# A change to a kernel

A Trainium2 kernel in Tile. Each change is traced through the code before it is run; then its result is given, and at the end why.

## The inputs

From the reference program:

~~~python
D_MODEL = 1024
BATCH = 1
SEQ = 128
DEPTH = 2
DEC_BATCH = 1
DEC_SEQ = 1024
PAST_LEN = 128
GRID_W = 64
HEAD_DIM = 64
A_HEADS = 8
A_KV_HEADS = 2
A_GROUP = A_HEADS // A_KV_HEADS
B_HEADS = 4
WINDOW = 128
BLOCK = 128
N_BAND = -(-WINDOW // BLOCK)
ROPE_BASE = 10000.0
ATT_SIZES = [A_HEADS * HEAD_DIM, A_KV_HEADS * HEAD_DIM, A_KV_HEADS * HEAD_DIM,
             B_HEADS * 2 * HEAD_DIM, B_HEADS * 2 * HEAD_DIM, B_HEADS * 2 * HEAD_DIM]
ATT_IN = sum(ATT_SIZES)
ATT_OUT = A_HEADS * HEAD_DIM + B_HEADS * 2 * HEAD_DIM
D_RNN = 1280
RNN_BLOCKS = 10
RNN_BW = D_RNN // RNN_BLOCKS
CONV_W = 4
CONV_LEFT = (CONV_W - 1) // 2
RGLRU_C = 8.0
D_FF = 4 * D_MODEL
N_ATT = (DEPTH + 1) // 2
N_REC = DEPTH // 2
EPS = 1e-6
SCALE = HEAD_DIM ** -0.5
NEG = -1e30
kernel_name = 'hybrid_diffusion_prefix_step'
F32 = jnp.float32
~~~

The reference program's inputs, by name, type and shape:

~~~text
x_prompt: float32 [1, 128, 1024]
x_sample: float32 [1, 1024, 1024]
cache_a_k: float32 [1, 1, 128, 2, 64]
cache_a_v: float32 [1, 1, 128, 2, 64]
cache_b_k: float32 [1, 1, 128, 4, 128]
cache_b_v: float32 [1, 1, 128, 4, 128]
state_fwd: float32 [1, 1, 1280]
state_bwd: float32 [1, 1, 1280]
c: float32 [1, 1024]
c_ctx: float32 [1024]
norm1: float32 [2, 1024]
norm2: float32 [2, 1024]
w_ada: float32 [2, 1024, 6144]
b_ada: float32 [2, 6144]
w_mlp1: float32 [2, 1024, 4096]
w_mlp2: float32 [2, 4096, 1024]
att_w_in: float32 [1, 1024, 2304]
att_w_out: float32 [1, 1024, 1024]
att_sink: float32 [1, 8]
att_lam_qk: float32 [1, 4, 64]
att_subln: float32 [1, 128]
rec_w_in: float32 [1, 1024, 2560]
rec_conv_w: float32 [1, 4, 1280]
rec_conv_b: float32 [1, 1280]
rec_w_a: float32 [1, 2, 10, 128, 128]
rec_b_a: float32 [1, 2, 1280]
rec_w_x: float32 [1, 2, 10, 128, 128]
rec_b_x: float32 [1, 2, 1280]
rec_lam: float32 [1, 2, 1280]
rec_w_out: float32 [1, 1280, 1024]
final_norm: float32 [1024]
~~~

## The kernel

This version passes the check below. Parts that the changes do not touch are left out, as marked.

~~~python
from contextlib import ExitStack
import concourse.bass as bass
import concourse.tile as tile
from concourse import mybir
from concourse._compat import with_exitstack
F32 = mybir.dt.float32
F16 = mybir.dt.float16
BF16 = mybir.dt.bfloat16
I32 = mybir.dt.int32
AF = mybir.ActivationFunctionType
ALU = mybir.AluOpType
AX = mybir.AxisListType.X
PSUM = bass.MemoryType.PSUM
DRAM = bass.MemoryType.DRAM
P = 128
D = 1024
KD = D // P
LAT = 1024
CTX = 128
NT = LAT + CTX
KW = NT + CTX
# ... lines 22 to 25 left out
NRB = 10
DRNN = NRB * P
# ... lines 28 to 39 left out
STB = 6
# ... lines 41 to 47 left out
class Net:
# ... lines 49 to 56 left out
        self.ps = pool("acc", 1, space=PSUM).tile([P, 4096], F32, tag="ps", name="ps")
        self.turn = self.aturn = self.sturn = 0
        self.loads = self.nc.sync
# ... lines 60 to 91 left out
        self.nc.vector.tensor_reduce(t, src, axis=AX, op=ALU.max, apply_absolute_value=True)
# ... lines 93 to 96 left out
        ps = self.bank(0)[:, o:]
# ... lines 98 to 111 left out
    def split(self, hi, lo, src, s=None, eng=None):
# ... lines 113 to 121 left out
    def stage_buffer(self, i=None):
        pool, n = self.stg
        i = self.sturn = (self.sturn + 1 if i is None else i) % n
        return pool.tile([P, self.wsize], F32, tag=f"st{i}", name=f"st{i}")
    def stage(self, ap, kt, m, i=None):
        st = self.stage_buffer(i)
        v = st[:, :kt * m].rearrange("p (k m) -> p k m", k=kt)
        self.loads.dma_start(out=v, in_=ap)
# ... lines 130 to 165 left out
        ps = self.bank(0)
# ... lines 167 to 178 left out
        self.sc = self.ctile([P, KD, 32], "sc")
# ... lines 180 to 193 left out
        self.bada = (bt[:, 0:48], bt[:, 48:96])
        pn = self.rows_to_cols("pn", [tl(a["norm1"]), tl(a["norm2"])], rp, "pn")
        self.norm = {(1, 0): pn[:, 0:8], (1, 1): pn[:, 8:16], (2, 0): pn[:, 16:24], (2, 1): pn[:, 24:32]}
        self.mod = [self.ctile([P, 48, 2], f"mod{l}") for l in range(2)]
# ... lines 198 to 249 left out
    def norm_params(self, l, which):
# ... lines 251 to 257 left out
        A, B = AB[:, 0], AB[:, 1]
# ... lines 259 to 273 left out
    def norm_chunk(self, X, c, rst, A, B, tmp, pooled=POOLED):
# ... lines 275 to 308 left out
    def normed(self, X, rst, np_, tmp, keep=False):
        def after(c):
            if c == 0:
                self.h, self.u = self.new_h(0), {}
            self.h_chunk(self.h, c)
            A, B = (np_[0] if isinstance(np_, list) else np_)[:2]
            self.u[c] = self.norm_chunk(X, c, rst, A, B, tmp[c] if keep else tmp, () if keep else POOLED)
        return after
    def finish_chunk(self, X, sq, rst, c, m, tmp, i=None):
# ... lines 318 to 322 left out
        if i == 0:
            nc.scalar.activation(q, X[:, m, a:b], AF.Square)
        else:
            t = tmp()[:, :n]
            nc.scalar.activation(t, X[:, m, a:b], AF.Square)
            eng = nc.vector if i >= 6 and c != 1 else nc.gpsimd
            eng.tensor_tensor(q, q, t, op=ALU.add)
        if i == KD - 1:
            ps = self.bank()
            bl = BLKS[c]
            for i, blk in enumerate(bl):
# ... lines 334 to 338 left out
    def residual(self, X, plan, xin, sq, rst, tmp, ahead, after):
        nc = self.nc
        def evac(ps, m, gc, c):
            a, b = CH[c]
            s = STREAM[c]
            nc.vector.scalar_tensor_tensor(X[:, m, a:b], ps[:, a:b], gc[:, s:s + 1], xin(m)[:, a:b], op0=ALU.mult, op1=ALU.add)
        def evac_all(ps, m, gc):
            x = xin(m)
            for s, (a, b) in zip(STREAM, CH) if isinstance(x, Cols) else enumerate(SEG):
                nc.vector.scalar_tensor_tensor(X[:, m, a:b], ps[:, a:b], gc[:, s:s + 1], xin(m)[:, a:b], op0=ALU.mult, op1=ALU.add)
# ... lines 349 to 354 left out
        for n in range(full):
# ... lines 356 to 358 left out
            if n == AH:
                ahead()
# ... lines 361 to 363 left out
            for c in range(3):
                self.finish_chunk(X, sq, rst, c, m, tmp)
        tail = [ent(n) for n in range(full, len(plan))]
        pss = [self.acct() for _ in tail]
        for c in range(3):
            for ps, (m, ws, hs, gc) in zip(pss, tail):
                self.gemm(ps, ws, hs, chunks=CH[c:c + 1])
                evac(ps, m, gc, c)
                self.finish_chunk(X, sq, rst, c, m, tmp)
            if c:
                after(c - 1)
        after(2)
    def mlp_first(self, l):
        w = self.first = Quad(self, self.a["w_mlp1"][l][:, 0:256].rearrange("(k p) m -> p k m", p=P), True)
        w.load()
        w.at = self.sturn
# ... lines 380 to 386 stand in the diff
        A, B, z, gate = np_
        NP = DFF // 256
        y = self.sm.tile([P, NP, 5], F32, tag="my", name="my", bufs=1)
        Ws, gcs, G, F, BT = {}, {}, {}, {}, {}
        pp = self.bank(1)[:, :2 * P]
        ends = [0, 0, 0]
        def load(it):
            kind, i, c = it
            if kind == "U":
                w = Quad(self, w1[:, 256 * i:256 * i + 256].rearrange("(k p) m -> p k m", p=P), True)
            else:
                w = Quad(self, w2[512 * i:512 * i + 512, 512 * c:512 * c + 512].rearrange("(k p) m -> p k m", p=P), False)
            Ws[it] = w
            w.load(seq.index(it) + 1 + first)
        def bits(it):
            kind, i, c = it
            w = Ws[it]
            if it != seq[0]:
# ... lines 405 to 414 left out
        def product(ps, ws, hs, first=True, last=True):
            n = len(ws)
            for k in range(n):
                for i, (a, b) in enumerate(((0, 0), (0, 1), (1, 0))):
                    nc.tensor.matmul(ps, ws[k][a], hs[k][b], start=first and k == 0 and i == 0, stop=last and k == n - 1 and i == 2,
                                     skip_group_check=not (first and last))
# ... lines 421 to 423 left out
        def block(w, j, H, tiles, out):
# ... lines 425 to 428 left out
            def p1():
                st["a"] = acc()
                product(st["a"], w.block(0, 0, 0, j), H["B11"], last=False)
                st["x"] = tiles("x")
                nc.scalar.activation(st["x"], st["a"], AF.Copy)
            def p2():
                product(st["a"], w.block(0, 0, 1, j), H["B21"], False)
                out(0, 0, st["a"])
            def prompt():
                for o in range(2):
                    product(pp[:, o * P:(o + 1) * P], w.block(0, o, 0, j) + w.block(0, o, 1, j), H["prompt"])
                out(None, 2, pp)
            def p6():
                st["b"] = acc()
                product(st["b"], w.block(1, 0, 0, j), H["T2"])
                st["y"] = add(tiles("y"), "b", "x")
            def p5():
                st["d"] = acc()
                product(st["d"], w.block(1, 1, 1, j), H["T1"])
# ... lines 448 to 480 left out
        def up(p):
            w = Ws["U", p, 0]
            f = F[p] = {}
            sc = y[:, p, 1:2]
# ... lines 485 to 529 left out
        def down(i, c):
            w, gc = Ws["D", i, c], gcs[i, c]
            pairs = G[2 * i], G[2 * i + 1]
            H = {n: [g[n] for g in pairs] for n in ("B11", "B21", "B22", "T1", "T2", "T3", "T4")}
            H["prompt"] = [g["prompt"][k] for k in range(2) for g in pairs]
            last = i == NP // 2 - 1
            def outs(j):
                def out(o, cc, t):
                    for o_ in range(2) if o is None else (o,):
                        m = 2 * j + o_
                        X_ = X[:, 4 * c + m, slice(*CH[cc])]
                        t_ = t[:, o_ * P:(o_ + 1) * P] if o is None else t
                        v.scalar_tensor_tensor(X_, t_, gc[:, m, STREAM[cc]:STREAM[cc] + 1], X_, op0=ALU.mult, op1=ALU.add)
                        if last:
                            finish(cc, 4 * c + m, ends[cc])
                            ends[cc] += 1
                return out
            def tiles(n, j=0):
                if n in ("22", "21"):
                    n = "t" if (n == "21") == (last and c == 1) else n
                return None if len(n) == 2 else R(("d" if j == 0 else "e") + n)
            if last and c:
                b = [block(w, j, H, lambda n, j=j: tiles(n, j), outs(j)) for j in range(2)]
                for j in range(2):
                    yield from (b[j][n] for n in ("1", "p", "2", "6", "7_", "4"))
                for n in ("5_", "3_"):
                    for j in range(2):
                        yield b[j][n]
                for cc in (0, 2, 1):
                    after(cc)
            else:
                for j in range(2):
                    b = block(w, j, H, tiles, outs(j))
                    yield from (b[n] for n in ORDER)
        def spread():
            h, u = self.h, self.u
            part = lambda k, c: tuple(t[:, slice(*CH[c])] for t in h[k])
            K4 = range(KD // 2)
# ... lines 568 to 570 left out
            BT["prompt"] = [part(k, 2) for k in range(KD)]
            dB = self.sm.tile([P, KD // 2], F32, tag="dB", name="dB", bufs=2)
# ... lines 573 to 575 left out
            for k in K4:
# ... lines 577 to 579 left out
                for n, t, b in (("T2", u22, B[:, 4 + k, 0:1]), ("T1", u11, None), ("T3", u12, dB[:, k:k + 1]), ("T4", u21, None)):
                    if n == "T1":
                        r = self.hk.tile([P, 2, 512], F16, tag=f"hk{k}_1", name=f"hk{k}_1")
                        hi, lo = r[:, 0], r[:, 1]
                    else:
                        hi, lo = f16(f"{n}_{k}")
                    BT[n].append((hi, lo))
# ... lines 587 to 589 left out
                        nc.scalar.activation(hi, t, AF.Identity, bias=b)
                        v.scalar_tensor_tensor(lo, t, b, hi, op0=ALU.add, op1=ALU.subtract)
        seq = [("U", 0, 0), ("U", 1, 0)]
        for i in range(NP // 2):
            seq += ([("U", 2 * i + 2, 0)] if 2 * i + 2 < NP else []) + [("D", i, 0), ("D", i, 1)]
# ... lines 595 to 622 stand in the diff
                bits(seq[n + 2])
        for n, it in enumerate(seq):
            todo = pieces(n)
            kind, i, c = it
            if (kind, i) == ("D", NP // 2 - 1):
                ahead(c)
            for k, step in enumerate(up(i) if kind == "U" else down(i, c)):
                step()
                if kind == "U" or k % 2:
                    next(todo, None)
            for _ in todo:
# ... lines 634 to 639 left out
            elif c and 2 * i + 2 < NP:
                hidden(2 * i + 2)
    def attention_setup(self, es):
        nc, a, tc = self.nc, self.a, self.tc
        v = nc.vector
        one = self.one = es.enter_context(tc.tile_pool(name="a1", bufs=1))
        two = self.two = es.enter_context(tc.tile_pool(name="a2", bufs=2))
# ... lines 647 to 651 left out
        t = two.tile([P, KW], F32, tag="t", name="t", bufs=1)
        o = 0
        for i, n in enumerate(self.cap):
            w = self.cap[n].shape[1]
            nc.sync.dma_start(out=t[:, o:o + w], in_=self.cap[n])
            v.tensor_reduce(cm[:, i:i + 1], t[:, o:o + w], axis=AX, op=ALU.max, apply_absolute_value=True)
# ... lines 658 to 664 stand in the diff
        lz = one.tile([P, 8], F32, tag="lz", name="lz")
        lp = lamt[:, 4:6]
        v.tensor_tensor(lp, lamt[:, 0:4:2], lamt[:, 1:4:2], op=ALU.mult)
        v.tensor_reduce(lz[:, 0:2], lp, axis=AX, op=ALU.add)
        nc.scalar.activation(lz[:, 0:2], lz[:, 0:2], AF.Exp)
        v.tensor_tensor(lz[:, 2:3], lz[:, 0:1], lz[:, 1:2], op=ALU.subtract)
        v.tensor_scalar(lz[:, 2:3], lz[:, 2:3], LAM_INIT, None, op0=ALU.add)
        nc.scalar.activation(lz[:, 3:4], lz[:, 2:3], AF.Abs)
        v.tensor_scalar(lz[:, 3:4], lz[:, 3:4], float(NT), 1.0, op0=ALU.mult, op1=ALU.add)
        nc.scalar.activation(lz[:, 3:4], lz[:, 3:4], AF.Ln)
# ... lines 675 to 681 stand in the diff
        v.tensor_copy(self.mkb[:, 2], self.ident)
    def attention(self, np_, es):
        nc, a, tc = self.nc, self.a, self.tc
        v = nc.vector
        A, B, z, gate = np_
# ... lines 687 to 689 left out
        one, two = self.one, self.two
        late = es.enter_context(tc.tile_pool(name="a3", bufs=2))
        cos, sin = self.rope
        ln_c, neg_lam, sink, mkb, cap = self.ln_c, self.neg_lam, self.sink, self.mkb, self.cap
        tmp = lambda: two.tile([P, KW], F32, tag="t", name="t", bufs=1)
        def cached(n, c0, w):
            t = two.tile([P, P], F32, tag="ck", name="ck")
# ... lines 697 to 709 left out
        oD = self.dram.tile([8, P, 2, NT], F16, tag="oD", name="oD")
# ... lines 711 to 713 left out
        todo = [("ka", 0), ("qa", 0), ("va", 0)]
        for h in range(4):
            todo += [("kb", h), ("qb", h)] + ([("qa", h + 1)] if h < 3 else []) + [("vb", h)]
        chunks = self.two_chunks + [self.chunk(w_in, col[k] + P * h) for k, h in todo[2:]]
        def prep(i):
            ch = chunks[i]
            kind, h = todo[i]
# ... lines 721 to 739 left out
        def tail(i, ps):
            kind, h = todo[i]
            q = res["q", kind, h]
            c = P * h
            if kind[0] == "v":
                V = (one if kind == "va" else late).tile([P, 2, 10, P], F16, tag=kind, name=kind)
# ... lines 746 to 748 left out
                t = two.tile([P, P], F32, tag="vo", name="vo", bufs=1)
# ... lines 750 to 767 left out
            off, n = (CTX, KW) if key else (0, NT)
            t = tmp()
            nc.scalar.activation(t[:, off:off + NT], ps[:, :NT], AF.Copy, scale=q[:, 3:4])
            if key:
# ... lines 772 to 781 stand in the diff
                nc.gpsimd.tensor_tensor(l2, l2, t2, op=ALU.add)
                yield
            if key:
                pk = self.bank(0)[:, 2 * P:]
                nc.tensor.transpose(pk[:, 0:P], ckt, self.ident)
                nc.tensor.transpose(pk[:, P:2 * P], t[:, KW - CTX:KW], self.ident)
                nc.scalar.activation(t[:, 0:CTX], pk[:, 0:P], AF.Copy, scale=q[:, 0:1])
                o = two.tile([P, P], F32, tag="vo", name="vo", bufs=1)
# ... lines 790 to 796 stand in the diff
            yield
            r = []
            for x in range(2):
                rows = slice(64 * x, 64 * x + 64)
                T = (one if kind == "ka" else two if kind == "qa" else late).tile([P, 2 if key else 1, n], F16, tag=f"{kind}{x}", name=f"{kind}{x}")
                for p in range(2):
                    nc.sync.dma_start(out=T[64 * p:64 * p + 64, :, :], in_=H[rows, :, :n] if key else H[rows, p:p + 1, :n])
                r.append(T)
# ... lines 805 to 810 left out
        def finish(w):
            for _ in work[w]:
                pass
        def projections():
            for i in range(2):
                for _ in prep(i):
                    pass
            self.setup_rest()
            first = [self.acct(1), self.acct(0)]
            self.gemm_by_chunks(first, [[(chunks[i].v[0][:, k], chunks[i].v[1][:, k]) for k in range(KD)] for i in range(2)])
            chunks[2].load()
            work["prep"] = prep(2)
            for i, ps in enumerate(first):
                for _ in tail(i, ps):
                    next(work["prep"], None)
            for i, (kind, h) in list(enumerate(todo))[2:]:
                finish("prep")
                W = chunks[i]
                if i + 1 < len(chunks):
                    chunks[i + 1].load()
                    work["prep"] = prep(i + 1)
                ps = self.acct(1)
                for k in range(KD):
                    if kind[0] == "v":
                        for blk in ((0, 1), (2,), (3,), (4,), (5,), (6,), (7,), (8,))[k]:
                            for kk in range(KD):
                                for p, (x, y) in enumerate(((0, 0), (1, 0), (0, 1))):
                                    nc.tensor.matmul(ps[:, blk * P:(blk + 1) * P], self.h[kk][x][:, blk * P:(blk + 1) * P], W.v[y][:, kk, :],
                                                     start=kk == 0 and p == 0, stop=kk == KD - 1 and p == 2)
                    else:
                        self.mm(ps, (W.v[0][:, k], W.v[1][:, k]), self.h[k], CH, k == 0, k == KD - 1)
                    if k == KD - 1:
                        finish("tail")
# ... lines 844 to 846 left out
            finish("tail")
        def transposed(W, nb):
            WT = late.tile([P, 18, P], F16, tag="WT", name="WT", bufs=4)
            nc.sync.dma_start_transpose(out=WT[:, :nb, :], in_=W)
            return WT
        class Unit:
            def high(u):
                S = u.whole()
                n = S.shape[1]
                u.W = late.tile([P, 2 * NT], F16, tag="W", name="W")[:, :2 * n]
# ... lines 857 to 868 left out
            def last(u):
# ... lines 870 to 938 left out
        class UnitB(Unit):
# ... lines 940 to 953 left out
            def peak(u, x):
                if x == 0:
                    u.S = late.tile([P, 2 * NT], F32, tag="S", name="S")[:, :2 * u.nk].rearrange("p (x n) -> p x n", x=2)
                    u.st = late.tile([P, 10], F32, tag="stB", name="stB", bufs=5)
# ... lines 958 to 976 left out
            def out(u):
                nb, V = u.nb, res["vb", u.h]
                u.po = self.bank(0)[:, P:2 * P]
                for bi, vb in enumerate(u.vbl):
                    for p, (wv, vv) in enumerate(((0, 0), (1, 0), (0, 1))):
                        nc.tensor.matmul(u.po, u.WT[:, wv * nb + bi, :], V[:, vv, vb, :], start=bi == 0 and p == 0, stop=bi == nb - 1 and p == 2)
            def store(u):
                i = u.n % 2
                ot = u.otile()
                if i == 0:
                    res["ss"] = late.tile([P, 12], F32, tag="ss", name="ss")
                u.ss = res["ss"]
                nc.scalar.activation(ot, u.po, AF.Copy, scale=u.st[:, 8:9])
                jk = late.tile([P, P], BF16, tag="jk", name="jk", bufs=1)
# ... lines 991 to 1001 left out
        for _ in range(KD):
            next(pr)
            piece()
        finish("tail")
# ... lines 1006 to 1013 stand in the diff
            done[0] += 1
            return next(pr, 0) != 0
        def slices(t):
            lead = int(t // 9)
            part = min(1.0, (t - 9 * lead) / LEAD)
            target = 32 * lead + 32 * part if lead < 3 else 96 + 24 * part
            while done[0] < target and advance():
                pass
        def ensure(kind, h):
            while (kind, h) not in res:
                if work["tail"].gi_frame is None and not advance():
# ... lines 1025 to 1031 stand in the diff
        def start(u):
            if u.kind == "B":
                ensure("kb", u.h)
                ensure("qb", u.h)
                u.scores(0)
# ... lines 1037 to 1051 left out
        def store(u):
            u.store()
            live.discard(u)
            if not live:
                while late_ends:
                    end(*late_ends.pop(0))
        def end(us):
            if live:
                late_ends.append((us,))
                return
            pt = self.bank(0)
            for i, u in enumerate(us):
# ... lines 1064 to 1067 left out
        for us, first, table in ((ua, -9, PLAN_A), (ub, 0, PLAN_B)):
            for i, u in enumerate(us):
# ... lines 1070 to 1073 left out
                if u.last():
# ... lines 1075 to 1080 left out
                for k, o in table:
                    t = max(t + 1e-4, first + i + o)
                    if k in fs:
                        events.append((t, fs[k]))
        for p in range(-9, 36 + 4):
            for o in PLAN_SLICE:
                events.append((p + o, lambda t=p + o: slices(t + 9)))
            for o in PLAN_TAIL:
                events.append((p + o, lambda: piece(("tail",))))
            for o in PLAN_PREP:
                events.append((p + o, lambda: piece(("prep",))))
            for o in PLAN_ADA:
                events.append((p + o, adas))
# ... lines 1094 to 1100 stand in the diff
        inv_o = self.ctile(1, "inv_o")
        v.tensor_copy(inv_o, oq[:, 4:5])
        return oD, inv_o
    def recurrent(self, np_, tps, xD2):
        nc, a, tc = self.nc, self.a, self.tc
        v = nc.vector
        A, B, z, mod = np_[0]
# ... lines 1108 to 1117 left out
        def bits(kind, c):
            w = W[kind, c]
            w.bits()
            sc = taps[kind, c] = tps.tile([P, 16], F32, tag="taps", name="taps")
            v.tensor_tensor(sc[:, 8:9], invh, w.q[:, 1:2], op=ALU.mult)
            if kind == "x":
                cw, cb = self.conv_bound
                v.tensor_scalar(sc[:, 14:15], w.q[:, 2:3], z[:, 2:3], 32.0, op0=ALU.mult, op1=ALU.mult)
                v.tensor_scalar(sc[:, 14:15], sc[:, 14:15], cw, cb, op0=ALU.mult, op1=ALU.add)
                v.tensor_scalar(sc[:, 14:15], sc[:, 14:15], 1e-6, None, op0=ALU.max)
                self.pow2(sc[:, 11:13], sc[:, 14:15], 15)
                v.tensor_tensor(sc[:, 13:14], sc[:, 12:13], sc[:, 12:13], op=ALU.mult)
                v.tensor_tensor(sc[:, 8:9], sc[:, 8:9], sc[:, 11:12], op=ALU.mult)
                v.tensor_scalar(sc[:, 9:11], self.convb[:, 2 * c:2 * c + 2], sc[:, 11:12], None, op0=ALU.mult)
                v.tensor_scalar(sc[:, 0:8].rearrange("p (j n) -> p j n", j=4), self.convw[:, :, 2 * c:2 * c + 2], sc[:, 8:9], None, op0=ALU.mult)
        def whole(kind, c):
            w = W[kind, c] = win(kind, c)
            w.load()
# ... lines 1136 to 1139 left out
        def common(i, k0, k1):
            inv, cc = pk[:, NRB + 2 * i:NRB + 2 * i + 1], pk[:, NRB + 2 * i + 1:NRB + 2 * i + 2]
            two = lambda t: t.rearrange("p (c t) -> p c t", t=2)
            v.tensor_tensor(two(pk[:, k0:k1]), two(yq[:, k0:k1, 1]), rw[:, k0 // 2:k1 // 2, 1].unsqueeze(2).to_broadcast([P, (k1 - k0) // 2, 2]),
# ... lines 1144 to 1153 left out
        def part(m):
            hi = self.wp.tile([P, self.wsize], F16, tag="hi", name="hi")
            lo = self.wp.tile([P, self.wsize], F16, tag="lo", name="lo")
            st, _ = self.stage(w_out[:early * P, m * P:(m + 1) * P].rearrange("(k p) m -> p k m", p=P), early, P)
# ... lines 1158 to 1160 left out
        def part_split(w, i, stage):
            hi, lo, src = w
# ... lines 1163 to 1171 left out
        def cols(m):
            st, _ = self.stage(w_out[:, m * P:(m + 1) * P].rearrange("(k p) m -> p k m", p=P), NRB, P)
            src = st[:, :DRNN]
# ... lines 1175 to 1182 left out
        with ExitStack() as es:
            two = es.enter_context(tc.tile_pool(name="r2", bufs=2))
            late = []
            def conv_start(n, ps):
                sc = taps["x", n // 2]
                xx[n] = two.tile([P, NT], F32, tag="xx", name="xx")
                nc.scalar.activation(xx[n], ps[:, :NT], AF.Identity, scale=sc[:, 2 + n % 2:3 + n % 2], bias=sc[:, 9 + n % 2:10 + n % 2])
            def conv(n, ps, js):
                x, sc = xx[n], taps["x", n // 2]
# ... lines 1192 to 1264 left out
            def step(n, Tp):
# ... lines 1266 to 1273 left out
                def load():
                    if w:
                        w.load()
                    gate_weights(n + 1)
# ... lines 1278 to 1341 left out
                def rows():
                    t, _ = self.stage(w_out[(n - 1) * 256:n * 256, :].rearrange("(k p) m -> p k m", p=P), 2, D)
# ... lines 1344 to 1369 left out
            with tc.manual_schedule(engines={mybir.EngineType.Activation, mybir.EngineType.DVE, mybir.EngineType.PE}):
# ... lines 1371 to 1398 left out
                def first(m):
                    gc = self.sm.tile([P, 2], F32, tag="gco", name="gco", bufs=8)
                    v.tensor_scalar(gc, mod[:, m, :], first_inv[0], None, op0=ALU.mult)
# ... lines 1402 to 1405 left out
                first(0)
# ... lines 1407 to 1416 left out
                first(1)
            ps = self.bank()
            nc.tensor.transpose(ps[:2 * NRB, :P], fin.rearrange("p d n -> p (d n)"), self.ident)
            ft = two.tile([2 * NRB, P], F32, tag="ft", name="ft", bufs=1)
# ... lines 1421 to 1423 left out
        def entry(m):
            gc = self.sm.tile([P, 2], F32, tag="gco", name="gco", bufs=8)
            v.tensor_scalar(gc, mod[:, m, :], inv, None, op0=ALU.mult)
# ... lines 1427 to 1429 left out
        yield [lambda m=m: entry(m) for m in range(KD)], xk
    def run(self):
        nc, a, tc, ctx = self.nc, self.a, self.tc, self.ctx
        v = nc.vector
        xD = self.dram.tile([KD, P, NT], F32, tag="xD", name="xD")
# ... lines 1435 to 1438 left out
        with tc.tile_pool(name="rows", bufs=1, side="right") as rp:
            self.setup(rp)
            with ExitStack() as es, tc.tile_pool(name="xt", bufs=1, side="right") as xp, tc.tile_pool(name="xu", bufs=3, side="right") as tp:
                ada = Ada(self, [(0, 0)], 1, lambda: xp.tile([P, 1024], F32, tag="st", name="st", bufs=STB),
                          lambda: tp.tile([P, 512], F32, tag="u", name="u"))
                X = xp.tile([P, KD, NT], F32, tag="X", name="X")
                ss = self.ctile(9, "ss0")
                def block(blk):
                    xt = xp.tile([P, D], F32, tag="xt", name="xt", bufs=4)
                    src = a["x_prompt"][0] if blk == 8 else a["x_sample"][0, blk * P:(blk + 1) * P, :]
                    self.last_x = nc.sync.dma_start(out=xt, in_=src)
# ... lines 1450 to 1453 left out
                    for k in range(KD):
                        nc.tensor.transpose(ps[:, k * P:(k + 1) * P], xt[:, k * P:(k + 1) * P], self.ident)
                    dst = X[:, :, blk * P:(blk + 1) * P]
                    srcv = ps[:, :D].rearrange("p (k t) -> p k t", k=KD)
                    nc.scalar.activation(dst[:, 0:4], srcv[:, 0:4], AF.Copy)
                    v.tensor_copy(dst[:, 4:8], srcv[:, 4:8])
# ... lines 1460 to 1471 stand in the diff
                        for ch in self.two_chunks:
                            ch.load(st=xp.tile([P, 1024], F32, tag="stw", name="stw", bufs=2))
                            ch.peak()
                            ch.bits()
                            ch.high()
# ... lines 1477 to 1483 stand in the diff
                        for _ in block(blk):
                            pass
                es.enter_context(tc.issue_after(self.last_x.ins))
                while ada.step():
# ... lines 1488 to 1490 left out
                for c in range(3):
# ... lines 1492 to 1495 left out
                    self.norm_chunk(X, c, rst, np1[0], np1[1], lambda: tp.tile([P, 512], F32, tag="u", name="u"))
                self.attention_setup(att)
                for c0, c1 in CH:
                    nc.sync.dma_start(out=xD[:, :, c0:c1].rearrange("k p t -> p k t"), in_=X[:, :, c0:c1])
        self.ada_todo = [(0, 1), (0, 2)] + [(1, t) for t in range(3)]
        oD, inv_o = self.attention(np1, att)
        att.close()
        np2 = self.norm_params(0, 2)
        xD2 = self.dram.tile([KD, P, NT], F32, tag="xD2", name="xD2")
# ... lines 1505 to 1508 left out
        with tc.tile_pool(name="X0", bufs=1) as xp, ExitStack() as es:
            X = xp.tile([P, KD, NT], F32, tag="X", name="X")
            buf = Bufs()
            buf.first(es.enter_context(tc.tile_pool(name="ra0", bufs=1)))
            buf.second(es.enter_context(tc.tile_pool(name="rb0", bufs=1)))
            sq = [buf("f0"), buf("f1"), buf("f2")[:, :P]]
# ... lines 1515 to 1517 left out
            for k in range(KD):
                for c, (c0, c1) in enumerate(CH):
                    nc.sync.dma_start(out=oc[c][k], in_=oD[k, :, :, c0:c1])
            w_out = a["att_w_out"][0]
            def entry(m):
                self.stg, self.wp, self.wsize = wa_set if m < 2 else wm_set
                hi, lo, q = self.wcols(w_out, m * P, P)
                nc.sync.dma_start(out=X[:, m], in_=xD[m])
                gc = self.sm.tile([P, 2], F32, tag="gco", name="gco", bufs=8)
                v.tensor_scalar(gc, np1[3][:, m, :], q[:, 1:2], inv_o, op0=ALU.mult, op1=ALU.mult)
                return m, [(hi[:, k], lo[:, k]) for k in range(KD)], o, gc
            plan = [lambda m=m: entry(m) for m in range(KD)]
            def ahead():
                wa.close()
                buf.third(es.enter_context(tc.tile_pool(name="rt0", bufs=1)))
                self.mlp_first(0)
            u = buf.ring(*KEEP)
            self.residual(X, plan, lambda m: X[:, m], sq, rst2, buf.ring("f3", "f4", "f5"), ahead,
                          self.normed(X, rst2, np2, [u, u, buf.ring("gt")], True))
            rst3 = self.rstd_cols("c")
            tps = ctx.enter_context(tc.tile_pool(name="taps", bufs=5, side="right"))
            tmp = buf.ring("T3_0", "T3_1", "T3_2", "T3_3", "T4_0", "T4_1")
            sqs = []
            def finish(c, m, i):
                if not sqs:
                    sqs.extend([buf("T2_0"), buf("T2_1"), buf("T2_2")[:, :P]])
                self.finish_chunk(X, sqs, rst3, c, m, tmp, i)
            nps = []
            def ahead(c):
                if c == 0:
# ... lines 1548 to 1554 stand in the diff
        yes = ExitStack()
        yp = yes.enter_context(tc.tile_pool(name="y1", bufs=1, side="right"))
        plan, xk = rec.send(yp)
        with tc.tile_pool(name="X1", bufs=1) as xp, ExitStack() as es:
            X = xp.tile([P, KD, NT], F32, tag="X", name="X")
            buf = Bufs()
            buf.first(es.enter_context(tc.tile_pool(name="ra1", bufs=1)))
            hk = lambda k, c: self.hk.tile([P, CH[c][1] - CH[c][0]], F32, tag=f"hk{k}_{c}", name=f"hk{k}_{c}")
            sq = [hk(7, c) for c in range(3)]
            rst4 = self.rstd_cols("d")
            def xin(m):
                if m < 2:
                    return xk[m]
                if m not in seen:
                    nc.sync.dma_start(out=X[:, m], in_=xD2[m])
                    seen.add(m)
                return X[:, m]
            seen = set()
            u = buf.ring(*KEEP)
            self.residual(X, plan, xin, sq, rst4, Ring([lambda i=i: hk(i, 1) for i in range(3, 7)]), lambda: self.mlp_first(1),
                          self.normed(X, rst4, np4, [u, u, buf.ring("gt")], True))
            yes.close()
            buf.second(es.enter_context(tc.tile_pool(name="rb1", bufs=1)))
            buf.third(es.enter_context(tc.tile_pool(name="rt1", bufs=1)))
# ... lines 1579 to 1581 left out
            tmp = buf.ring("T3_0", "T3_1", "T3_2", "T3_3")
            ots = Ring([lambda i=i: hk(i // 2, i % 2) for i in range(16)])
            def finish(c, m, i):
                if not sqs:
                    sqs.extend([buf("T2_0"), buf("T2_1"), buf("T2_2")[:, :P]])
                self.finish_chunk(X, sqs, rst5, c, m, tmp, i)
            def scales(c):
                for i in range(2 - 2 * c):
                    t = buf(f"T4_{i}").rearrange("p (k c) -> p k c", k=4)
                    for k in range(4):
                        v.tensor_scalar(t[:, k], self.ident, self.fnorm[:, 4 * i + k:4 * i + k + 1], None, op0=ALU.mult)
                        dg.append(t[:, k])
            def final(c):
                for blk in BLKS[c]:
                    dst = self.o[0][0] if blk == 8 else self.o[1][0, blk * P:(blk + 1) * P, :]
                    r = rst5[:, blk:blk + 1]
                    for i in range(2):
                        ps = self.bank()
                        for k in range(4):
                            nc.tensor.matmul(ps[:, k * P:(k + 1) * P], X[:, 4 * i + k, blk * P:(blk + 1) * P], dg[4 * i + k], start=True, stop=True)
# ... lines 1602 to 1607 left out
            self.mlp(1, X, np4, buf, finish, scales, final)
# ... lines 1609 to 1615 left out
class Bufs:
    def __init__(self):
        self.pools = []
    def first(self, p):
# ... lines 1620 to 1622 left out
    def third(self, p):
        self.t = p
    def __call__(self, tag):
        k = tag[0]
        if tag == "gp":
            return self.b.tile([P, 2, 2 * P], F16, tag=tag, name=tag, bufs=3)
# ... lines 1629 to 1631 left out
        if k == "e":
            tag = {"ex": "f0", "ey": "f1", "ew": "f2", "et": "f3"}[tag]
        return pool.tile([P, 512], F32, tag=tag, name=tag, bufs=2 if k == "g" else 1)
    def ring(self, *tags):
        return Ring([lambda t=t: self(t) for t in tags])
# ... lines 1637 to 1654 stand in the diff
        n = self.net
        nc = n.nc
        while self.loaded or self.todo:
# ... lines 1658 to 1671 stand in the diff
            yield True
# ... lines 1673 to 1684 stand in the diff
        self.net, self.ap, self.kt, self.m, self.n = net, ap, kt, m, kt * m
    def load(self, i=None, st=None):
        if st is None:
            st = self.net.stage_buffer(i)
        self.st = st
        self.last = self.net.loads.dma_start(out=st[:, :self.n].rearrange("p (k m) -> p k m", k=self.kt), in_=self.ap)
    def rows(self):
        self.t = self.net.rowmax(self.st[:, :self.n])
    def over(self):
        n = self.net
# ... lines 1695 to 1699 left out
    def bits(self):
        self.net.pow2(self.q, self.q[:, 2:3], 15)
    def high(self):
        n = self.net
        self.hi = n.wp.tile([P, n.wsize], F16, tag="hi", name="hi")
        n.nc.scalar.activation(self.hi[:, :self.n], self.st[:, :self.n], AF.Copy, scale=self.q[:, 0:1])
    def low(self):
        n = self.net
        lo = n.wp.tile([P, n.wsize], F16, tag="lo", name="lo")
# ... lines 1709 to 1713 left out
class Quad(Chunk):
    def __init__(self, net, ap, up):
        super().__init__(net, ap, 8 if up else 4, 256 if up else 512)
        self.up = up
    def peak(self):
        n = self.net
# ... lines 1720 to 1726 left out
    def bits(self, inv=None):
        n, q = self.net, self.q
# ... lines 1729 to 1734 left out
    def parts(self):
        n = self.net
        v = [n.wp.tile([P, n.wsize], F16, tag=tag, name=tag) for tag in ("hi", "lo")]
        self.v.append(v)
        for i in range(2):
            c = slice(1024 * i, 1024 * i + 1024)
            sc = self.q[:, 0:1] if self.up else self.q[:, 4 + i:5 + i]
            n.nc.scalar.activation(v[0][:, c], self.st[:, c], AF.Copy, scale=sc)
            n.nc.vector.scalar_tensor_tensor(v[1][:, c], self.st[:, c], sc, v[0][:, c], op0=ALU.mult, op1=ALU.subtract)
# ... lines 1744 to 1746 left out
        for _ in self.parts():
            pass
    def prepare(self):
        self.v = []
        yield from self.parts()
        e = self.net.nc.gpsimd
        if self.up:
            a = self.st.rearrange("p (k t o c) -> p o k t c", k=2, t=4, o=2)
            each = [lambda o, k: a[:, o, k]]
        else:
            a = self.st.rearrange("p (t k j o c) -> p o k j t c", t=2, k=2, j=2, o=2)
            each = [lambda o, k, j=j: a[:, o, k, j] for j in range(2)]
        for b in each:
            e.tensor_tensor(b(1, 1), b(1, 0), b(1, 1), op=ALU.add)
            e.tensor_tensor(b(1, 0), b(0, 0), b(1, 0), op=ALU.subtract)
            e.tensor_tensor(b(0, 0), b(1, 1), b(0, 0), op=ALU.subtract)
            e.tensor_tensor(b(0, 1), b(0, 1), b(0, 0), op=ALU.subtract)
        yield
        yield from self.parts()
# ... lines 1766 to 1821 left out
~~~

## The check

Each version is built for the chip and then run in the instruction-level simulator with its race detector on. The run must end, and the outputs must be finite and agree with the reference within bounds. A version can fail by a data race, a semaphore race, a deadlock, NaN or inf, wrong values, a read of memory that it has not written, or a refusal by the build. The simulator fills memory that was never written with NaN and refuses most reads of bytes that still belong to an earlier tile. Tile gives a tile its slot at its first write; tiles of one tag take their slots in the order in which the code first writes them, while other ready work may be reordered; a deadlock over slots is found when the kernel is built.

## Change 1, to the kernel above

~~~diff
--- before.py
+++ after.py
@@ -380,7 +380,7 @@
         w.peak()
         w.bits()
         w.plain()
-    def mlp(self, l, X, np_, R, finish, ahead, after, ada_todo=()):
+    def mlp(self, l, X, np_, R, finish, ahead, after):
         nc = self.nc
         v = nc.vector
         w1, w2 = self.a["w_mlp1"][l], self.a["w_mlp2"][l]
@@ -595,28 +595,17 @@
             seq += [("U", 2 * i + 3, 0)] if 2 * i + 3 < NP else []
         Ws[seq[0]] = self.first
         first = self.first.at + 1
-        ada = Ada(self, ada_todo, 0, None, lambda: R("dt"))
         load(seq[1])
         bits(seq[0])
         Ws[seq[1]].peak()
         bits(seq[1])
         def pieces(n):
-            if n and ada.todo:
-                ada.stage = lambda: self.stage_buffer(n + 1 + first)
-                ada.load(4)
-            elif n + 2 < len(seq):
+            if n + 2 < len(seq):
                 load(seq[n + 2])
             yield
             if n + 1 < len(seq):
-                for k, _ in enumerate(Ws[seq[n + 1]].prepare()):
+                for _ in Ws[seq[n + 1]].prepare():
                     yield
-                    if k == 0:
-                        while ada.loaded:
-                            ada.step()
-                        for _ in range(3):
-                            ada.step()
-                        if n + 2 < len(seq) and seq[n + 2] not in Ws:
-                            load(seq[n + 2])
             if n + 2 < len(seq):
                 Ws[seq[n + 2]].peak()
                 yield
@@ -658,7 +647,7 @@
             o += w
         self.across(cm[:, 4:8], cm[:, 0:4])
         self.cmax = {"ka": cm[:, 4:5], "va": cm[:, 5:6], "kb": cm[:, 6:7], "vb": cm[:, 7:8]}
-        lamt = two.tile([P, 512], F32, tag="t2", name="t2", bufs=1)[:, :384].rearrange("p (a e) -> p a e", a=6)
+        lamt = two.tile([P, 512], F32, tag="HL", name="t2", bufs=1)[:, :384].rearrange("p (a e) -> p a e", a=6)
         nc.sync.dma_start(out=lamt[:, 0:4], in_=a["att_lam_qk"][0].partition_broadcast(P))
         self.sink = one.tile([P, 8], F32, tag="sink", name="sink")
         nc.sync.dma_start(out=self.sink, in_=a["att_sink"][0].partition_broadcast(P))
@@ -675,7 +664,7 @@
         v.tensor_scalar(lz[:, 3:4], lz[:, 3:4], -1.0, LN2_14, op0=ALU.mult, op1=ALU.add)
         v.tensor_scalar(lz[:, 4:5], lz[:, 2:3], -1.0, None, op0=ALU.mult)
         self.ln_c, self.neg_lam = lz[:, 3:4], lz[:, 4:5]
-        mk = two.tile([P, 512], F32, tag="t2", name="t2", bufs=1)[:, :2 * P].rearrange("p (a t) -> p a t", a=2)
+        mk = two.tile([P, 512], F32, tag="HL", name="t2", bufs=1)[:, :2 * P].rearrange("p (a t) -> p a t", a=2)
         nc.sync.dma_start(out=mk, in_=a["consts"][:, P:3 * P].rearrange("p (a t) -> p a t", a=2))
         self.mkb = one.tile([P, 3, P], BF16, tag="mkb", name="mkb")
         v.tensor_copy(self.mkb[:, 0:2], mk)
@@ -772,10 +761,12 @@
                 ckt = cached(kind[1] + "_k", c, P)
             yield
             lat = t[:, off:off + LAT]
+            H = two.tile([P, 2, KW], F16, tag="HL", name="HL", bufs=1)
+            flat = H.rearrange("p a n -> p (a n)").bitcast(F32)
             for half in range(2):
                 sl = slice(512 * half, 512 * half + 512)
                 l2 = lat[:, sl]
-                t2 = two.tile([P, 512], F32, tag="t2", name="t2", bufs=1)
+                t2 = flat[:, sl]
                 v.stream_shuffle(t2, l2, mask=[(i + 16) % 32 for i in range(32)])
                 nc.gpsimd.tensor_tensor(l2, l2, cos[:, sl], op=ALU.mult)
                 nc.gpsimd.tensor_tensor(t2, t2, sin[:, sl], op=ALU.mult)
@@ -790,7 +781,6 @@
                 nc.scalar.activation(o, pk[:, P:2 * P], AF.Copy, scale=q[:, 1:2])
                 nc.sync.dma_start(out=nak if kind == "ka" else nbk[:, c:c + P], in_=o)
             yield
-            H = two.tile([P, 2, KW], F16, tag="HL", name="HL", bufs=1)
             nc.scalar.activation(H[:, 0, :n], t[:, :n], AF.Copy)
             nc.gpsimd.tensor_tensor(H[:, 1, :n], t[:, :n], H[:, 0, :n], op=ALU.subtract)
             yield
@@ -1006,8 +996,8 @@
         ua = [UnitA(j, n) for j in range(4) for n in range(9)]
         ub = [UnitB(h, n) for h in range(4) for n in range(9)]
         def sa():
-            return late.tile([P, 512], F32, tag="sa", name="sa", bufs=3)
-        ada = Ada(self, self.ada_todo, 1, sa, lambda: late.tile([P, 512], F32, tag="sa", name="at", bufs=3))
+            return late.tile([P, 1024], F32, tag="sa", name="sa", bufs=2)
+        ada = Ada(self, self.ada_todo, 1, sa, lambda: late.tile([P, 512], F32, tag="sa", name="at", bufs=2))
         ada.load()
         done = [0]
         def advance():
@@ -1025,7 +1015,7 @@
                     raise AssertionError
                 next(work["tail"], None)
         def adas():
-            if len(ada.loaded) < 2:
+            if len(ada.loaded) < (1 if ada.turning else 2):
                 ada.load()
             ada.step()
         live = set()
@@ -1094,7 +1084,8 @@
         for _, f in sorted(events, key=lambda e: e[0]):
             f()
         while ada.todo:
-            ada.load()
+            if not ada.turning:
+                ada.load()
             ada.step()
         while ada.step():
             pass
@@ -1460,12 +1451,12 @@
                     yield
                 self.two_chunks = [self.chunk(a["att_w_in"][0], c0) for c0 in (512, 0)]
                 for _ in range(2):
-                    ada.load(2)
+                    ada.load()
                 for blk in range(4):
                     g = block(blk)
                     next(g)
                     for _ in range(2):
-                        ada.load(2)
+                        ada.load()
                         ada.step()
                     if blk == 1:
                         self.setup_norms(rp)
@@ -1477,7 +1468,7 @@
                             ch.low()
                     next(g)
                 while ada.todo:
-                    ada.load(2)
+                    ada.load()
                     ada.step()
                 with tc.issue_after(ada.last.ins):
                     for blk in range(4, 9):
@@ -1548,7 +1539,7 @@
                     nps.extend([self.norm_params(1, 1), self.norm_params(1, 2), self.recurrent(nps, tps, xD2)])
                 else:
                     next(nps[2])
-            self.mlp(0, X, np2, buf, finish, ahead, self.normed(X, rst3, nps, tmp), [(1, t) for t in range(3, 3)])
+            self.mlp(0, X, np2, buf, finish, ahead, self.normed(X, rst3, nps, tmp))
             np4, rec = nps[1:]
             for k in range(KD):
                 nc.sync.dma_start(out=xD2[k], in_=X[:, k])
@@ -1637,18 +1628,17 @@
 class Ada:
     def __init__(self, net, todo, bank, stage, tmp):
         self.net, self.bank, self.stage, self.tmp = net, bank, stage, tmp
-        self.todo = [(l, t, k, g) for l, t in todo for k in range(KD) for g in range(4)]
+        self.todo = [(l, t, h, k) for l, t in todo for h in range(2) for k in range(KD)]
         self.loaded = []
+        self.turning = False
         self.g = self.steps()
-    def load(self, n=1):
+    def load(self):
         if self.todo:
-            l, t, k, g = self.todo[0]
-            n = min(n, 4 - g)
-            del self.todo[:n]
+            l, t, h, k = self.todo.pop(0)
             st = self.stage()
-            c = t * 2048 + 512 * g
-            self.last = self.net.loads.dma_start(out=st[:, :512 * n], in_=self.net.a["w_ada"][l][k * P:(k + 1) * P, c:c + 512 * n])
-            self.loaded.append((l, t, k, g, n, st))
+            c = t * 2048 + 1024 * h
+            self.last = self.net.loads.dma_start(out=st, in_=self.net.a["w_ada"][l][k * P:(k + 1) * P, c:c + 1024])
+            self.loaded.append((l, t, h, k, st))
     def step(self):
         return next(self.g, None)
     def steps(self):
@@ -1658,14 +1648,15 @@
             if not self.loaded:
                 yield False
                 continue
-            l, third, k, g0, w, st = self.loaded.pop(0)
-            if k == 0 and g0 == 0:
+            l, third, h, k, st = self.loaded.pop(0)
+            if k == 0 and h == 0:
                 ps = n.bank(self.bank)
-            for g in range(w):
-                nc.tensor.matmul(ps[32 * (g0 + g):32 * (g0 + g) + 32, :], n.sc[:, k, :], st[:, 512 * g:512 * g + 512],
-                                 start=k == 0, stop=k == KD - 1, tile_position=(0, 32 * (g0 + g)))
+            for g in range(4):
+                nc.tensor.matmul(ps[32 * g:32 * g + 32, 256 * h:256 * h + 256], n.sc[:, k, :], st[:, 256 * g:256 * g + 256],
+                                 start=k == 0, stop=k == KD - 1, tile_position=(0, 32 * g))
+            self.turning = k == KD - 1 and h == 1
             yield True
-            if k < KD - 1 or g0 + w < 4:
+            if not self.turning:
                 continue
             t = self.tmp()
             nc.scalar.activation(t, ps, AF.Copy)
@@ -1673,12 +1664,14 @@
             tr = n.bank(self.bank)
             for s in range(4):
                 nc.tensor.transpose(tr[:, s * P:(s + 1) * P], t[:, s * P:(s + 1) * P], n.ident)
+            self.turning = False
             yield True
-            m = n.mod[l][:, 16 * third:16 * third + 16, :].rearrange("p (g s) c -> p g s c", s=4)
-            src = tr.rearrange("p (s g z) -> p g s z", s=4, g=4)
-            b = n.bada[l][:, 16 * third:16 * third + 16].rearrange("p (g s) -> p g s", s=4)
-            for c in range(2):
-                nc.vector.tensor_tensor(m[:, :, :, c], src[:, :, :, c], b, op=ALU.add)
+            m = n.mod[l][:, 16 * third:16 * third + 16, :].rearrange("p (h g s) c -> p h g s c", h=2, g=4)
+            src = tr.rearrange("p (h s g z) -> p h g s z", h=2, s=2, g=4)
+            b = n.bada[l][:, 16 * third:16 * third + 16].rearrange("p (h g s) -> p h g s", h=2, g=4)
+            for i in range(2):
+                for c in range(2):
+                    nc.vector.tensor_tensor(m[:, i, :, :, c], src[:, i, :, :, c], b[:, i], op=ALU.add)
             yield True
 class Chunk:
     def __init__(self, net, ap, kt, m):
~~~

### Trace

1. The diff in order, without judgement.
 - `mlp` loses `ada_todo`, its `Ada` object, and the `ada` branches in `pieces`.
 - `lamt` and `mk` move from tag `t2` to tag `HL` (pool `two`, `bufs=1`).
 - In `tail`, `H` is created before the rotary loop. `t2` becomes a slice of `flat`, an F32 view of `H`; the later `H` line goes.
 - `sa` tiles go from three of 512 F32 to two of 1024; `at` shares that tag.
 - `adas` and the closing loop consult `ada.turning`.
 - The setup `Ada` calls `load()` instead of `load(2)`; the `mlp` call loses its empty list.
 - `Ada` work items become `(l, t, h, k)`; the matmuls write `[32, 256]` pieces, and the final adds change layout.

2. Does the `mlp` removal take any needed work away? The old argument was `[(1, t) for t in range(3, 3)]`, which is empty, and the second call passed nothing. So `ada.todo` was always empty, the `elif` always chose `load(seq[n + 2])`, and `ada.step()` only advanced a generator with nothing to do. The guarded late `load` found its key already in `Ws`. The yields of `pieces` keep the same count. This closes.

3. `lamt` under `HL`: its slice needs 384 of 512 F32, so 2048 bytes. `H` is 2·1280 F16 = 5120 bytes, which sets the slot size. `lamt` is last read by the visible ops producing `lz[:, 0:2]`, before `mk` first writes in code order. `mk` is read by the copy into `mkb`, and `H` comes later in `attention`. Each handover goes backward in code, so the single slot turns over.

4. Shape of the alias: `H` is `[P, 2, 1280]` F16, flattened to 2560 F16, hence 1280 F32. `t2 = flat[:, sl]` uses columns 0:512, then 512:1024, bytes 0–2047 and 2048–4095. Both lie inside and are 4-byte aligned. VectorE and GpSimd operands all remain in SBUF, so the engines are legal.

5. Can `H[:, 0, :n]` (bytes up to 2559) overwrite `t2` while GpSimd still reads it? The activation reads `t[:, :n]`, which holds both `l2` halves. Each half is finished by `nc.gpsimd.tensor_tensor(l2, l2, t2, op=ALU.add)`, the last reader of its `t2`. The true dependency through `t` therefore puts the activation after both adds, even without relying on byte tracking of the view. `H[:, 1]` reads `H[:, 0]` as well as `t`, so it follows too. The alias is safe inside one tail.

6. Does any byte read from `H` lack a write? The DMA takes `H[rows, :, :n]` or `H[rows, p:p + 1, :n]`, and both planes are written over `:n` (1280 for keys, 1152 for queries). Leftover rotary bytes beyond `n` are not read.

7. Does the earlier first write of `H` make a slot cycle? The new `H` now waits at `stream_shuffle` on VectorE for the previous `H`, rather than at the later ScalarE copy. The previous `H` ends with its DMAs into `T`, which were emitted in the earlier tail; `finish("tail")` precedes a new tail, and the first two tails run in sequence. Those DMAs need a `T` slot: `ka` is written once, and `qa`, `kb`, `qb` have two slots, so head h+1 takes the slot of head h−1. The plan constants that place that head's last scores are left out. The same `H` chain existed before with ScalarE as the waiter a few yields later; only the waiting engine and its position move. Nothing printed makes a forward edge.

8. Space in the attention: tag `t2` gives up 2048 bytes; `sa` goes from 3·2048 = 6144 to 2·4096 = 8192 bytes. The net is zero.

9. Slots of `sa` by hand. One tile is loaded first. Trip one: `loaded` is 1 < 2, so tile 1 is loaded, then tile 0 is consumed. Trip two: tile 2 takes tile 0's slot, whose matmuls are already emitted. This continues to trip sixteen: tile 16 is loaded, tile 15 (`h=1, k=7`) is consumed, and `turning` becomes true. Next call: `loaded` is 1, the limit is 1, so no load; `at` takes tile 15's slot and ScalarE writes it. Next: again no load, the transposes read `at`, and `turning` clears. Next: one load takes `at`'s slot, and the adds follow. Then `loaded` is 2, nothing is loaded, and tile 16 is consumed. Every wait points at emitted instructions.

10. The closing loop loads whenever not turning, without the limit of two. If entered with two tiles loaded and items left, a third tile would be requested before its slot's matmuls are emitted, and at a later turn `at` could compete with two unconsumed tiles. Is it entered so? There are 5·16 = 80 items and 15 turning steps; before there were 160 loads. The number of `adas` events depends on `PLAN_ADA`, which is left out. The calls needed drop from about 175 to about 95, so this loop is less likely to have work than in the passing version. No failure can be shown here.

11. Setup `Ada`: 16 items. There are two loads, then 4·2 with a step each, then six more with a step each. At most three tiles are outstanding against `STB = 6`, and `tmp` uses tag `u`. The item count equals the old 32/2 = 16, so pacing is unchanged.

12. PSUM groups: quadrant g of one bank receives `h=0`, k=0..7 in columns 0:256, then `h=1` in 256:512. Does `start` at `h=1, k=0` harm the first half? The Trainium skill's PSUM page says it clears the written-bits of the bank over those quadrants, not the data. The first half already had its k=7 matmul, since `todo` has `h` outside `k`, and PE matmuls complete in program order. No further accumulation lands on columns 0:256, so the sums stand. Column tiles 32g match the output start partitions.

13. Indices: weight column 2048t + 1024h + 256g + j lands at row 32g + z, column 256h + j. Transpose block s covers columns 128s, so s = 2h + s'. The result column is 256h + 128s' + 32g + z, matching `"p (h s g z)"`. The feature chunk is 8h + 2g + s', matching `(h g s)` in `m` and `b`. For h=1, g=3, s'=1 this is 15, the last of 16. Each add has shape `[P, 4, 2]` on all operands, with one PSUM input.

14. Weighing: no certain fault was found. The riskiest new access is `flat` inside `H`, closed by `H[:, 0]` reading `t` after both GpSimd adds; second is the `sa` rotation, closed by the `turning` limit. What remains is unseen pacing in the attention plan. The forecast is that the version passes.

Verdict before the run: it passes the check (chance of passing: 84 in 100).

### Result

The version passed the check. It also gave the right result on a Trainium2 chip.

## Why change 1 passed

A near version deadlocked:

~~~text
DeadlockException: Deadlock detected!
Tile at_1802 (needed by I-1803, InstActivation from kernel.py::1659) is waiting for a slot of tag 'sa' of pool 'a3' (bufs=2); all of that tag's slots are held by sa_1724, sa_1800.
Tile st0_8341 (needed by I-8342, InstDMACopy from kernel.py::1679) is waiting for a slot of tag 'st0' (without tag= or offset=, a tile's tag is its name) of pool 'stga' (bufs=1); all of that tag's slots are held by st0_8323.
Tile st1_8555 (needed by I-8556, InstDMACopy from kernel.py::1679) is waiting for a slot of tag 'st1' (without tag= or offset=, a tile's tag is its name) of pool 'stgm' (bufs=1); all of that tag's slots are held by st1_8359.
[cut]
~~~

From that version to this one:

~~~diff
--- before.py
+++ after.py
@@ -1016,5 +1016,5 @@
                 next(work["tail"], None)
         def adas():
-            if len(ada.loaded) < 2:
+            if len(ada.loaded) < (1 if ada.turning else 2):
                 ada.load()
             ada.step()
@@ -1085,5 +1085,6 @@
             f()
         while ada.todo:
-            ada.load()
+            if not ada.turning:
+                ada.load()
             ada.step()
         while ada.step():
@@ -1630,4 +1631,5 @@
         self.todo = [(l, t, h, k) for l, t in todo for h in range(2) for k in range(KD)]
         self.loaded = []
+        self.turning = False
         self.g = self.steps()
     def load(self):
@@ -1653,6 +1655,7 @@
                 nc.tensor.matmul(ps[32 * g:32 * g + 32, 256 * h:256 * h + 256], n.sc[:, k, :], st[:, 256 * g:256 * g + 256],
                                  start=k == 0, stop=k == KD - 1, tile_position=(0, 32 * g))
+            self.turning = k == KD - 1 and h == 1
             yield True
-            if k < KD - 1 or h == 0:
+            if not self.turning:
                 continue
             t = self.tmp()
@@ -1662,4 +1665,5 @@
             for s in range(4):
                 nc.tensor.transpose(tr[:, s * P:(s + 1) * P], t[:, s * P:(s + 1) * P], n.ident)
+            self.turning = False
             yield True
             m = n.mod[l][:, 16 * third:16 * third + 16, :].rearrange("p (h g s) c -> p h g s c", h=2, g=4)
~~~

It could most easily have broken at the turn of `Ada` in attention, where weight tiles and the work tile `at` share tag `sa` with two slots.

Take the first third. Call 16 loads tile 16 and consumes tile 15, leaving one tile waiting. In the near version `len(ada.loaded) < 2` is still true on the next call, so tile 17 takes tile 15's freed slot. Only then does the step ask for `at`. Both slots hold tiles of the next third. Their matmuls come later in the generator and (likely, since `bank` is left out) overwrite the bank that `at`'s activation must first read.

The message names this: `at_1802`, needed by InstActivation, waits while `sa_1724` and `sa_1800` hold every slot. Its `st0` and `st1` entries are likely consequences.

Here `self.turning = k == KD - 1 and h == 1` is set at the last matmuls, and `(1 if ada.turning else 2)` lowers the limit to one. Tile 17 is not loaded, so `at` gets tile 15's slot. `self.turning = False` comes only after the transposes, `at`'s readers.

The rule comes from the message and Tile's slot rule: a tile cannot take a slot whose holders can be released only by work behind it.

The trace in hindsight. Step 9 decided it: the limit of one keeps a slot for `at`, and its call-by-call count recounts correctly. Step 14 ranked the `H` alias above it, but the near version failed at the `sa` rotation.

One size in step 3 is false: "its slice needs 384 of 512 F32, so 2048 bytes". The slice is 1536 bytes; the whole tile is 2048. Nothing hangs on it.

Step 10 rested on the left-out `PLAN_ADA`. Its closing-loop doubt is real in the code: once past a turn, loading on each non-turning pass can leave two tiles waiting at a later turn. The pass shows this plan does not end in that deadlock; another plan is not run. Step 7's doubt about left-out plan constants is likewise settled for this plan.

To carry over. When a work tile shares a tag with prefetched tiles and the slot count is cut, count by hand at the point where the work tile is first written: the prefetch must leave one slot whose last reader does not sit behind that tile.
